# A change to a kernel

A Trainium2 kernel in Tile. Each change is traced through the code before it is run; then its result is given, and at the end why.

## The inputs

From the reference program:

~~~python
D_MODEL = 1024
BATCH = 1
SEQ = 512
DEPTH = 1
CONV_WIDTH = D_MODEL // 2
CONV_KERNEL = 31
N_HEADS = 8
HEAD_DIM = 64
ATT_WIDTH = N_HEADS * HEAD_DIM
N_BRANCH = 2
D_FF = -(-8 * D_MODEL // (3 * 256)) * 256
IN_COLS = 2 * CONV_WIDTH + 3 * ATT_WIDTH + N_BRANCH * D_MODEL
Q_BLOCK = 128
EPS = 1e-6
RET_HEADS = 8
RET_HEAD_DIM = 64
RET_WIDTH = RET_HEADS * RET_HEAD_DIM
RET_CHUNK = 128
MLA_HEADS = 8
MLA_NOPE_DIM = 64
MLA_ROPE_DIM = 32
MLA_V_DIM = 64
MLA_Q_RANK = 256
MLA_KV_RANK = 128
MLA_WIDTH = MLA_HEADS * MLA_V_DIM
MIX_WIDTH = RET_WIDTH + MLA_WIDTH
IN_WIDTH = 4 * RET_WIDTH + MLA_Q_RANK + MLA_KV_RANK + MLA_ROPE_DIM
D_FF_2 = 2816
CONV_WIDTH_2 = 3
ROPE_BASE = 10000.0
_drawn_inputs = setup_inputs
def setup_inputs(seed=0):
    out = dict(first_inputs(seed))
    for name, value in second_inputs(seed + 1).items():
        if name != "x":
            out[name + "_2"] = value
    return out
def setup_inputs(seed=0):
    import zlib
    import numpy as np
    out = dict(_drawn_inputs(seed))
    spreads = {}
    factors = {'pre_mix_g': 3.869,
     'post_mix_g': 3.693,
     'pre_ffn_g': 3.872,
     'post_ffn_g': 5.016,
     'conv_b': 4.258,
     'conv_ln_g': 6.907,
     'conv_ln_b': 7.653,
     'attn_norm_w_2': 3.933,
     'ret_gn_w_2': 8.0,
     'mla_q_norm_w_2': 8.0,
     'mla_kv_norm_w_2': 8.0,
     'ffn_norm_w_2': 13.995,
     'conv_b_2': 27.351,
     'final_norm_w_2': 8.355}
    for name, (base, spread) in spreads.items():
        noise = np.random.default_rng([zlib.crc32(name.encode()), seed]).standard_normal(out[name].shape)
        drawn = base * np.exp(spread * noise) if base else spread * noise
        out[name] = __import__('jax').numpy.asarray(drawn.astype(out[name].dtype))
    for name, factor in factors.items():
        out[name] = (out[name] * factor).astype(out[name].dtype)
    return out
~~~

## The kernel

This version passes the check below. Parts that the changes do not touch are left out, as marked.

~~~python
from contextlib import ExitStack
import numpy as np
import concourse.bass as bass
import concourse.tile as tile
from concourse import mybir
F32 = mybir.dt.float32
F32R = mybir.dt.float32r
BF16 = mybir.dt.bfloat16
I32 = mybir.dt.int32
AF = mybir.ActivationFunctionType
ALU = mybir.AluOpType
AX = mybir.AxisListType
PSUM = bass.MemoryType.PSUM
D = 1024
S = 512
KB = 8
NT = 4
NH = 8
DFF = 2816
NF = DFF // 128
TAPS = 31
EPS = 1e-6
NEG = -1e30
PI = float(np.float32(np.pi))
TWO_PI = 2.0 * np.pi
INV_FREQ = [float.fromhex(t) for t in """
# ... lines 27 to 35 left out
VEC = (
# ... lines 37 to 41 left out
VOFF = {}
NVEC = 0
# ... lines 44 to 46 left out
ROWS = ("post_mix_g", "ga1", "post_ffn_g", "ga2", "final_norm_w_2")
C_ID, C_STRICT, C_CAUSAL, C_KDEC, C_QDEC, C_FREQ = 0, 128, 256, 384, 416, 448
NCONST = 480
ORDER = (
# ... lines 51 to 54 left out
STICK_FILL = (
# ... lines 56 to 58 left out
WIN_OF = {"q": 8, "k": 12}
ORDER += [("win", 8), ("win", 12)]
for _f in STICK_FILL:
    ORDER += [(n, m) if n == "gate" else ("win", WIN_OF[n] + m) for n, m in _f]
for _p in range(4):
    ORDER += [("gate", 2 * _p), ("gate", 2 * _p + 1), ("cout", _p), ("aout", _p)]
# ... lines 65 to 69 left out
for _g in (1, 0, 2):
    ORDER += [("win2", 4 * _g + i) for i in range(4)]
ORDER += [("rg", 0), ("rg", 1), ("uq", 0), ("uq", 1), ("ukv", 0), ("rg", 2), ("rg", 3)]
ORDER += [("wo2", k) for k in range(8)]
for _m in range(NF):
    ORDER += [("up", _m), ("up", NF + _m)]
ORDER += [("down", k) for k in range(NF)]
AOFF = (0, 512, 896, 1152)
AGRP = ((0,), (1,), (2, 3))
NST = 2
def build(tc, nc, a, stop=None):
    stacks = []
    def pool(name, bufs=1, side="left", **kw):
        s = ExitStack()
        p = s.enter_context(tc.tile_pool(name=name, bufs=bufs, side=side, reuse_waits="tile", **kw))
        stacks.append(s)
        return p, s
    def close(*ss):
        for s in ss:
            s.close()
    def finish():
        for s in reversed(stacks):
            s.close()
    def dumpit(name, ap):
        if name in a:
            nc.sync.dma_start(out=a[name], in_=ap)
# ... lines 96 to 101 left out
    def pt():
        ps_t = psT.tile([128, 512], F32, tag="t", name="ps_t")
        return ps_t
    def pp():
        ps_p = psP.tile([128, 512], F32, tag="p", name="ps_p")
        return ps_p
    vec = const.tile([128, NVEC], F32)
    cst = const.tile([128, NCONST], F32)
    identb = const.tile([128, 128], BF16)
    strictb = const.tile([128, 128], BF16)
    causalb = const.tile([128, 128], BF16)
    ones = const.tile([128, 128], F32)
    mhalf = const.tile([128, 8], F32)
    eps1k = const.tile([128, 1], F32)
    zero = const.tile([128, 1], F32)
    halfpi = const.tile([128, 1], F32)
    cact = const.tile([128, 8], F32)
    adab1 = const.tile([128, 48], F32)
    modA = const.tile([128, 2, 8], F32)
    modB = const.tile([128, 2, 8], F32)
    an32 = const.tile([128, 16], F32)
    lat = const.tile([128, 3], F32)
    cos2 = const.tile([128, NT, 64], F32)
    sin2 = const.tile([128, NT, 64], F32)
    cosp = const.tile([128, NT, 32], F32)
    sinp = const.tile([128, NT, 32], F32)
    hh = hpool.tile([128, KB, S], F32R)
    hl = hpool.tile([128, KB, S], F32R)
    ident = cst[:, C_ID:C_ID + 128]
    def vcol(name, i):
        o = VOFF[name] + i
        return vec[:, o:o + 1]
    class W:
        nxt = 0
        got = 0
        ready = {}
        count = 0
        pool_lo = staticmethod(lambda n: True)
    def emit_slab():
        key = ORDER[W.nxt]
        W.nxt += 1
        src = a["w_" + key[0]][key[1]]
        n = src.shape[1]
        w_st = ring.tile([128, 1024], F32, tag="st", bufs=NST, name="w_st")
        w_hi = ring.tile([128, 1024], F32R, tag="hi", bufs=4, name="w_hi")
        w_lo = ring.tile([128, 1024], F32R, tag="lo", bufs=4, name="w_lo")
        nc.sync.dma_start(out=w_st[:, :n], in_=src)
        nc.scalar.copy(w_hi[:, :n], w_st[:, :n])
        W.count += 1
        lo_of(w_lo[:, :n], w_st[:, :n], w_hi[:, :n], nc.gpsimd if W.pool_lo(W.count) else nc.vector)
        W.ready[key] = (w_hi, w_lo)
    def prefetch(n):
        while W.nxt < min(len(ORDER), W.got + n):
            emit_slab()
    def slab(key, ahead=2):
        assert ORDER[W.got] == key, (ORDER[W.got], key)
        W.got += 1
        if W.nxt < W.got:
            emit_slab()
        prefetch(ahead)
        return W.ready.pop(key)
    def mm3(out, lh, ll, rh, rl, start, stop):
        nc.tensor.matmul(out=out, lhsT=lh, rhs=rh, start=start, stop=False)
        nc.tensor.matmul(out=out, lhsT=lh, rhs=rl, start=False, stop=False)
        nc.tensor.matmul(out=out, lhsT=ll, rhs=rh, start=False, stop=stop)
    def lo_of(out, src, hi, eng=None):
        (eng or nc.vector).tensor_tensor(out=out, in0=src, in1=hi.bitcast(F32), op=ALU.subtract)
    def mtile(ps, w, rh, rl, nk, width, c0=0, t0=0, t1=S):
        wh, wl = w
        for k in range(nk):
            c = k * width + c0
            mm3(
                ps[:, t0:t1], wh[:, c:c + 128], wl[:, c:c + 128],
                rh[:, k, t0:t1], rl[:, k, t0:t1], k == 0, k == nk - 1,
            )
    def transposes(ps, srcs):
        for j, s in enumerate(srcs):
            r = s.shape[1]
            nc.tensor.transpose(out=ps[:r, j * 128:(j + 1) * 128], in_=s, identity=ident)
    def rstd(ss0, ss1, n_eps):
        q = sm.tile([128, 1], F32, tag="q", name="q")
        if ss1 is None:
            nc.vector.tensor_tensor(out=q, in0=ss0, in1=n_eps, op=ALU.add)
        else:
            nc.vector.scalar_tensor_tensor(
                out=q, in0=ss0, scalar=ss1, in1=n_eps, op0=ALU.add, op1=ALU.add
            )
        r = sm.tile([128, 1], F32, tag="r", name="r")
        nc.gpsimd.tensor_tensor(out=r, in0=q, in1=mhalf[:, 0:1], op=ALU.pow)
        return r
    def sumsq(src, jp):
        ss = sm.tile([128, 1], F32, tag="ss", name="ss")
        junk = jp.tile([128, 1024], BF16, tag="junk", name="junk", bufs=1)
        n = src.shape[1]
        nc.scalar.activation(out=junk[:, :n], in_=src, func=AF.Square, accum_out=ss)
        return ss
    def norm_of(x_t, jp, xn):
        r = rstd(sumsq(x_t, jp), None, eps1k)
        nc.vector.tensor_scalar(out=xn, in0=x_t, scalar1=r, scalar2=None, op0=ALU.mult)
    def evac_h(ps, kb, t0, n, sc, bi, ep):
        dh = hh[:, kb, t0:t0 + n]
        dl = hl[:, kb, t0:t0 + n]
        if bi is None:
            nc.scalar.activation(out=dh, in_=ps, func=AF.Identity, scale=sc)
            nc.vector.scalar_tensor_tensor(
                out=dl, in0=ps, scalar=sc, in1=dh.bitcast(F32), op0=ALU.mult, op1=ALU.subtract
            )
        else:
            nc.scalar.activation(out=dh, in_=ps, func=AF.Identity, scale=sc, bias=bi)
            hf = ep.tile([128, 512], F32, tag="hf", name="hf", bufs=2)
            nc.vector.tensor_scalar(
                out=hf[:, :n], in0=ps, scalar1=sc, scalar2=bi, op0=ALU.mult, op1=ALU.add
            )
            lo_of(dl, hf[:, :n], dh, nc.gpsimd)
    def to_h(xns, t0, scale, bias, ep):
        n = len(xns) * 128
        for kb in range(KB):
            ps = pt()
            transposes(ps, [xn[:, kb * 128:(kb + 1) * 128] for xn in xns])
            evac_h(ps[:, :n], kb, t0, n, scale(kb), bias(kb) if bias else None, ep)
    def gemm_tok(keys, operand, ncols, resident, seg=1):
        halves = (ncols + 511) // 512
        w = ncols // halves
        banks = {}
        for tt in range(NT):
            for hf in range(halves):
                banks[tt, hf] = (pt if tt == 0 and halves == 2 else pp)()
        nk = len(keys)
        ws = {}
        def run(ks, tts, hfs=range(halves)):
            for kk in ks:
                wh, wl = ws[kk]
                for j in range(seg):
                    rh, rl = operand(kk * seg + j)
                    for tt in tts:
                        hs = slice(tt * 128, tt * 128 + 128)
                        for hf in hfs:
                            c = j * ncols + hf * w
                            mm3(
                                banks[tt, hf][:, :w], rh[:, hs], rl[:, hs], wh[:, c:c + w], wl[:, c:c + w],
                                kk == 0 and j == 0, kk == nk - 1 and j == seg - 1,
                            )
        for kk in range(nk - resident):
            ws[kk] = slab(keys[kk])
            run([kk], range(NT))
        tail = range(nk - resident, nk)
        for kk in tail:
            ws[kk] = slab(keys[kk], 2 if kk < nk - 1 else 0)
        for tt in range(NT):
            for hf in range(halves):
                run(tail, (tt,), (hf,))
            if tt == NT - 1:
                prefetch(2)
            yield tt, banks
    def h_operand(k):
        return hh[:, k, :], hl[:, k, :]
    def update(banks, tt, x_in, x_out, grow, bp):
        if grow is None:
            for hf in range(2):
                cs = slice(512 * hf, 512 * hf + 512)
                nc.vector.tensor_tensor(out=x_out[:, cs], in0=banks[tt, hf], in1=x_in[:, cs], op=ALU.add)
            return
        r = rstd(sumsq(banks[tt, 0], bp), sumsq(banks[tt, 1], bp), eps1k)
        for hf in range(2):
            cs = slice(512 * hf, 512 * hf + 512)
            y = bp.tile([128, 512], F32, tag="y", name="y", bufs=2)
            nc.vector.scalar_tensor_tensor(
                out=y, in0=banks[tt, hf], scalar=r, in1=grow[:, cs], op0=ALU.mult, op1=ALU.mult
            )
            (nc.vector if hf == 0 else nc.gpsimd).tensor_tensor(
                out=x_out[:, cs], in0=x_in[:, cs], in1=y, op=ALU.add
            )
    def boundary(gen, x_in, x_out, grow, scale, bias, bp, after=None):
        xns = []
        for tt, banks in gen:
# ... lines 277 to 280 left out
            xn = bp.tile([128, D], F32, tag="xn", name="xn", bufs=3)
# ... lines 282 to 286 left out
    class ADA:
        pool, tag, bufs = ring, "st", NST
    def ada_acc(chunk, ap_):
        accs = []
        for hf in range(2):
            ad = ADA.pool.tile([128, 4, 256], F32, tag=ADA.tag, bufs=ADA.bufs, name="ad")
            nc.sync.dma_start(out=ad, in_=a["ada"][chunk][:, 4 * hf:4 * hf + 4, :])
            accs.append((ad, ap_.tile([128, 256], F32, tag=f"acc{hf}", name="acc", bufs=1)))
        for b in range(4):
            for hf, (ad, acc) in enumerate(accs):
                sc = cact[:, 4 * hf + b:4 * hf + b + 1]
                if b == 0:
                    nc.vector.tensor_scalar(out=acc, in0=ad[:, b, :], scalar1=sc, scalar2=None, op0=ALU.mult)
                else:
                    nc.vector.scalar_tensor_tensor(
                        out=acc, in0=ad[:, b, :], scalar=sc, in1=acc, op0=ALU.mult, op1=ALU.add
# ... lines 303 to 308 left out
        ps = pt()
# ... lines 310 to 321 left out
    def ga_row(i, grow, ap_, q, gp=None):
        cs = slice(q * 256, (q + 1) * 256)
        gr = (gp or ap_).tile([128, 2, 256], F32, tag="gr", name="gr", bufs=1)
        for j in range(2):
# ... lines 326 to 329 left out
        ps = pt()
# ... lines 331 to 342 left out
    cacc = endp.tile([128, 4, S], F32)
    of = endp.tile([128, 4, S], F32)
    gat = endp.tile([128, 8, S], F32)
# ... lines 346 to 348 left out
    xs = xin.tile([128, NT, D], F32)
    pos = xin.tile([128, NT], I32)
    for tt in range(NT):
        (nc.scalar if tt % 2 else nc.sync).dma_start(out=xs[:, tt, :], in_=a["x"][tt * 128:(tt + 1) * 128, :])
    nc.gpsimd.dma_start(out=cst, in_=a["const"])
    nc.gpsimd.dma_start(out=pos, in_=a["positions"])
    nc.scalar.activation(out=cact, in_=vec[:, 0:8], func=AF.Silu)
    for _n in ("pre_mix_g", "pre_ffn_g"):
        _o = VOFF[_n]
# ... lines 358 to 378 left out
    def rotary():
        posf = xin.tile([128, NT], F32)
        ang = xin.tile([128, NT, 32], F32)
        rn = xin.tile([128, NT, 32], F32)
# ... lines 383 to 403 left out
        nc.vector.tensor_scalar(out=ang, in0=ang, scalar1=PI, scalar2=-PI, op0=ALU.min, op1=ALU.max)
        nc.scalar.activation(out=sin2[:, :, 32:64], in_=ang, func=AF.Sin)
        nc.scalar.activation(out=rn, in_=ang, func=AF.Abs)
        nc.scalar.activation(out=cos2[:, :, 0:32], in_=rn, func=AF.Sin, scale=-1.0, bias=halfpi)
        nc.vector.tensor_copy(cos2[:, :, 32:64], cos2[:, :, 0:32])
        nc.vector.tensor_scalar(
# ... lines 410 to 414 left out
        nc.vector.tensor_copy(sinp[:, :, 16:32], sin2[:, :, 32:64:2])
    glu_ps = [pp() for _ in range(6)]
    ADA.pool, ADA.tag, ADA.bufs = adp, "ad", 6
    for kb in range(KB):
        ada_cols(0, kb, "pre_mix_g", accp)
        ps = pt()
        transposes(ps, [xs[:, tt, kb * 128:(kb + 1) * 128] for tt in range(NT)])
        evac_h(ps, kb, 0, S, modA[:, 0, kb:kb + 1], modB[:, 0, kb:kb + 1], adp)
        wh, wl = slab(("glu", kb))
        for j in range(6):
            mm3(
                glu_ps[j], wh[:, j * 128:(j + 1) * 128], wl[:, j * 128:(j + 1) * 128],
                hh[:, kb, :], hl[:, kb, :], kb == 0, kb == KB - 1,
            )
    ADA.pool, ADA.tag, ADA.bufs = ring, "st", NST
    rotary()
    close(adp_s, xin_s)
    dumpit("d_h", hh.bitcast(F32))
    vpool, v_s = pool("vpool")
    v1 = vpool.tile([128, NT, NH, 128], F32R)
    cpool, c_s = pool("cpool")
    upad = cpool.tile([128, 4, TAPS - 1 + S], F32)
# ... lines 437 to 440 left out
    def glu_evac(m, val, gate):
        sg = etmp.tile([128, S], F32, tag="sg", name="sg")
        nc.scalar.activation(out=sg, in_=gate, func=AF.Sigmoid)
        nc.vector.tensor_tensor(out=upad[:, m, TAPS - 1:], in0=sg, in1=val, op=ALU.mult)
    def conv_all():
        for m0 in (0, 2):
            for j in range(TAPS):
                for m in (m0, m0 + 1):
                    if j == 0:
# ... lines 450 to 452 left out
                        )
                    else:
                        nc.vector.scalar_tensor_tensor(
                            out=cacc[:, m, :], in0=upad[:, m, j:j + S], scalar=vcol("conv_w", 4 * j + m),
                            in1=cacc[:, m, :], op0=ALU.mult, op1=ALU.add,
                        )
                if j % 3 == 2:
                    yield
        for tt in range(NT):
            ps = pt()
            transposes(ps, [cacc[:, m, tt * 128:(tt + 1) * 128] for m in range(4)])
            st = sm.tile([128, 6], F32, tag="bst", name="st")
            mv = sm.tile([128, 2], F32, tag="bmv", name="mv")
            nc.vector.bn_stats(out=st, in_=ps)
            nc.vector.bn_aggr(out=mv, in_=st)
            q = sm.tile([128, 1], F32, tag="q", name="q")
            nc.vector.tensor_scalar(out=q, in0=mv[:, 1:2], scalar1=EPS, scalar2=None, op0=ALU.add)
            r = sm.tile([128, 1], F32, tag="r", name="r")
            nc.gpsimd.tensor_tensor(out=r, in0=q, in1=mhalf[:, 0:1], op=ALU.pow)
            nc.vector.tensor_scalar(
                out=upad[:, tt, TAPS - 1:], in0=ps, scalar1=mv[:, 0:1], scalar2=r, op0=ALU.subtract, op1=ALU.mult
            )
            yield
        for m in range(4):
            ps = pt()
            transposes(ps, [upad[:, tt, TAPS - 1 + m * 128:TAPS - 1 + (m + 1) * 128] for tt in range(NT)])
            s = etmp.tile([128, S], F32, tag="sg", name="s")
            nc.scalar.activation(
                out=s, in_=ps, func=AF.Sigmoid, scale=vcol("conv_ln_g", m), bias=vcol("conv_ln_b", m)
            )
            nc.vector.tensor_scalar(
                out=cacc[:, m, :], in0=ps, scalar1=vcol("conv_ln_g", m), scalar2=vcol("conv_ln_b", m),
                op0=ALU.mult, op1=ALU.add,
            )
            nc.gpsimd.tensor_tensor(out=cacc[:, m, :], in0=cacc[:, m, :], in1=s, op=ALU.mult)
            yield
    for m in range(3):
        glu_evac(m, glu_ps[m], glu_ps[3 + m])
    val = pp()
    mtile(val, slab(("win", 3)), hh, hl, KB, 128)
    gate = pp()
    mtile(gate, slab(("win", 7)), hh, hl, KB, 128)
    glu_evac(3, val, gate)
    conv = conv_all()
    def step(g, n=1):
        for _ in range(n):
            next(g, None)
    def evac_v(ps, vt):
        src = (ps if len(ps.shape) == 3 else ps.rearrange("p (h e) -> p h e", e=64))
        nc.scalar.copy(vt[:, :, 0:64], src)
        lo_of(vt[:, :, 64:128], src, vt[:, :, 0:64])
# ... lines 504 to 507 left out
    def halves_of(b):
        return slice(64 * b, 64 * b + 64), slice(64 - 64 * b, 128 - 64 * b)
    def evac_stat(ps, p):
        t = []
        for b in range(2):
            st = p.tile([128, S], F32R, tag=f"st{b}", name=f"st{b}")
            o, z = halves_of(b)
            nc.scalar.copy(st[o], ps[o])
            lo_of(st[z], ps[o], st[o])
            t.append(st)
        return t
    def evac_mov(ps, p):
        t = []
        ml = p.tile([128, S], F32R, tag="ml", name="ml")
        for b in range(2):
            mt = p.tile([128, S], F32R, tag=f"mv{b}", name=f"mv{b}")
            o, z = halves_of(b)
            nc.scalar.copy(mt[o], ps[o])
            nc.scalar.copy(mt[z], ps[o])
            lo_of(ml[o], ps[o], mt[o])
            t.append(mt)
        return t, ml
    def a_tiles(p):
        ah, al = {}, {}
        for g, n in enumerate((512, 384, 384)):
            ah[g] = p.tile([128, n], F32R, tag=f"ah{g}", name="ah", bufs=2)
            al[g] = p.tile([128, n], F32R, tag=f"al{g}", name="al", bufs=2)
        return ah, al
    def a_slice(at, kb, c0, n):
        g = min(kb, 2)
        c = (256 if kb == 3 else 0) + c0
        return at[g][:, c:c + n]
    def a_transposes(blocks, p):
        ah, al = a_tiles(p)
        for g, grp in enumerate(AGRP):
            ps = pt()
            srcs = [blocks[i][:, kb * 128:(kb + 1) * 128] for kb in grp for i in range(kb, NT)]
            transposes(ps, srcs)
            n = 128 * len(srcs)
            nc.scalar.copy(ah[g][:, :n], ps[:, :n])
            lo_of(al[g][:, :n], ps[:, :n], ah[g][:, :n])
        return ah, al
    def av(vt, h, at, bank=pt):
        ps = bank()
        for kb in range(NT):
            n = S - kb * 128
            for j in range(2):
                nc.tensor.matmul(
                    out=ps[:, kb * 128:S], lhsT=vt(kb, h), rhs=a_slice(at[j], kb, 0, n),
                    start=(kb == 0 and j == 0), stop=(kb == NT - 1 and j == 1),
                )
        return ps
    def combine(ps, h, dst, p):
        o, z = halves_of(h % 2)
        part = p.tile([128, S], F32, tag="part", name="part", bufs=1)
        nc.scalar.copy(part[o], ps[z])
        nc.vector.tensor_tensor(out=dst[o], in0=ps[o], in1=part[o], op=ALU.add)
    def stick_head(h):
        p, b = divmod(h, 2)
        o, _ = halves_of(b)
        qs, ks, kl = qk[p]
        blocks = []
        for i in range(NT):
            n = (i + 1) * 128
            qb = slice(i * 128, n)
            z = pp()
            nc.tensor.matmul(out=z[:, :n], lhsT=qs[b][:, qb], rhs=ks[b][:, :n], start=True, stop=False)
            nc.tensor.matmul(out=z[:, :n], lhsT=qs[b][o, qb], rhs=kl[o, :n], start=False, stop=False)
            nc.tensor.matmul(out=z[:, qb], lhsT=identb, rhs=strictb, start=False, stop=True)
            sp = apool.tile([128, n], F32, tag=f"sp{i}", name="sp")
            kp = apool.tile([128, S], F32, tag="kp", name="kp")
            nc.scalar.activation(out=kp[:, :n], in_=z[:, :n], func=AF.Sigmoid, scale=-0.125)
            nc.scalar.activation(out=sp, in_=z[:, :n], func=AF.Sigmoid, scale=0.125)
            nc.vector.tensor_tensor_scan(
                out=kp[:, :n][:, ::-1], data0=kp[:, :n][:, ::-1], data1=zero.broadcast_to([128, n]),
                initial=1.0, op0=ALU.mult, op1=ALU.add,
            )
            (nc.gpsimd if h < 6 else nc.vector).tensor_tensor(
                out=sp[:, 0:n - 1], in0=sp[:, 0:n - 1], in1=kp[:, 1:n], op=ALU.mult
            )
            blocks.append(sp)
        yield
        at = a_transposes(blocks, apool)
        yield
        combine(av(lambda kb, h: v1[:, kb, h, :], h, at), h, of[:, p, :], apool)
        yield
    def pipeline(heads, order, between):
        n = len(heads)
        for t in range(n + len(order) - 1):
            for s in order:
                if 0 <= t - s < n:
                    next(heads[t - s])
            between(t)
    def gate_tile(m):
        g = pp()
        mtile(g, slab(("gate", m)), hh, hl, KB, 128)
        return g
    qk = {}
    def qk_tile(n, p):
        ps = pp()
        mtile(ps, slab(("win", WIN_OF[n] + p)), hh, hl, KB, 128)
        if n == "q":
            qk[p] = (evac_stat(ps, qkp),)
        else:
            qk[p] += evac_mov(ps, qkp)
    def stick_between(t):
        for n, m in STICK_FILL[t] if t < len(STICK_FILL) else ():
            if n == "gate":
                g = gate_tile(m)
                nc.scalar.activation(out=gat[:, m - 8, :], in_=g, func=AF.Sigmoid)
            else:
                qk_tile(n, m)
            step(conv, 3)
        if t >= 5:
            ada_cols(1, t - 5, "pre_ffn_g", accp)
# ... lines 623 to 627 left out
    close(a_s, qk_s, e_s, c_s, v_s)
    W.pool_lo = lambda n: False
    mpool, m_s = pool("mpool", side="right")
    mh = mpool.tile([128, KB, S], F32R)
    ml_ = mpool.tile([128, KB, S], F32R)
    spl, spl_s = pool("spl")
    u2h = spl.tile([128, 4, S], F32R)
    u2l = spl.tile([128, 4, S], F32R)
    oh = spl.tile([128, 4, S], F32R)
    ol = spl.tile([128, 4, S], F32R)
    mtmp, mt_s = pool("mtmp", 4)
    grow_p, _gs = pool("growp", side="right")
    ADA.pool, ADA.tag, ADA.bufs = mtmp, "ad", 2
    grow1 = grow_p.tile([128, D], F32)
    for p in range(4):
        gs = []
        for j in range(2):
            g = gate_tile(2 * p + j)
            sg = endp.tile([128, S], F32, tag="sg", name="sg", bufs=2) if p == 0 else mtmp.tile(
                [128, S], F32, tag="sg", name="sg"
            )
            nc.scalar.activation(out=sg, in_=g, func=AF.Sigmoid)
            gs.append(sg)
        if p == 0:
            for m in range(4):
                nc.scalar.copy(u2h[:, m, :], cacc[:, m, :])
                lo_of(u2l[:, m, :], cacc[:, m, :], u2h[:, m, :])
                nc.scalar.copy(oh[:, m, :], of[:, m, :])
                lo_of(ol[:, m, :], of[:, m, :], oh[:, m, :])
        cw = slab(("cout", p))
        for j in range(2):
            yc = pp()
            mtile(yc, cw, u2h, u2l, 4, 256, c0=128 * j)
            nc.vector.tensor_tensor(out=gs[j], in0=gs[j], in1=yc, op=ALU.mult)
        aw = slab(("aout", p))
        for j in range(2):
            m = 2 * p + j
            ya = pp()
            mtile(ya, aw, oh, ol, 4, 256, c0=128 * j)
            nc.vector.tensor_tensor(out=gat[:, m, :], in0=gat[:, m, :], in1=ya, op=ALU.mult)
            nc.gpsimd.tensor_tensor(out=gs[j], in0=gs[j], in1=gat[:, m, :], op=ALU.add)
            nc.scalar.copy(mh[:, m, :], gs[j])
            lo_of(ml_[:, m, :], gs[j], mh[:, m, :])
        for kb in ((5, 6), (7,), (), ())[p]:
            ada_cols(1, kb, "pre_ffn_g", accp)
        for q in ((0,), (1, 2), (3,), ())[p]:
            ga_row(0, grow1, accp, q, mtmp)
    dumpit("d_m", mh.bitcast(F32))
    ADA.pool, ADA.tag, ADA.bufs = ring, "st", NST
    close(mt_s, spl_s, endp_s)
    xpool, x_s = pool("xp")
    x1 = xpool.tile([128, NT, D], F32)
    nc.sync.dma_start(out=x1, in_=a["x"].rearrange("(t p) d -> p t d", p=128))
    bp, bp_s = pool("bp1")
    gen = gemm_tok([("wo", k) for k in range(8)], lambda k: (mh[:, k, :], ml_[:, k, :]), D, 4)
    x1t = lambda tt: x1[:, tt, :]
    boundary(
        gen, x1t, x1t, grow1, lambda kb: modA[:, 1, kb:kb + 1], lambda kb: modB[:, 1, kb:kb + 1], bp
    )
    dumpit("d_x1", x1)
    dumpit("d_h2", hh.bitcast(F32))
    close(bp_s, _gs, m_s)
    if stop == "wo":
        return finish()
    def ffn_in(tag, evac, extra=None, split=None):
        first = []
        for m in range(2):
            first.append((pp(), slab((tag, m)), pp(), slab((tag, NF + m), 2 - m)))
        for t0 in (0, 256):
            for g, wg, u, wu in first:
                mtile(g, wg, hh, hl, KB, 128, 0, t0, t0 + 256)
                mtile(u, wu, hh, hl, KB, 128, 0, t0, t0 + 256)
        for m, (g, _, u, _) in enumerate(first):
            evac(m, g, u)
        for m in range(2, NF):
            if extra:
                extra(m)
            if m >= NF - 4:
                split(m - NF + 4)
            g = pp()
            mtile(g, slab((tag, m)), hh, hl, KB, 128)
            u = pp()
            mtile(u, slab((tag, NF + m)), hh, hl, KB, 128)
            evac(m, g, u)
    def g_operand(gf, gp):
        made = {}
        def get(k):
            if k not in made:
                gh = gp.tile([128, S], F32R, tag="gh", name="gh", bufs=6)
                gl = gp.tile([128, S], F32R, tag="gl", name="gl", bufs=6)
                nc.scalar.copy(gh, gf[:, k, :])
                lo_of(gl, gf[:, k, :], gh)
                made[k] = (gh, gl)
            return made[k]
        return get
    gpool, g_s = pool("gpool")
    gf = gpool.tile([128, NF, S], F32)
    grow2 = gpool.tile([128, D], F32)
    g1 = g_operand(gf, gpool)
    ftmp, f_s = pool("ftmp", 2)
    def evac1(m, g, u):
        sg = ftmp.tile([128, S], F32, tag="sg", name="sg")
        nc.scalar.activation(out=sg, in_=g, func=AF.Silu)
        nc.vector.tensor_tensor(out=gf[:, m, :], in0=sg, in1=u, op=ALU.mult)
    ad2, ad2_s = pool("ad2")
    ffn_in("fin", evac1, lambda m: ga_row(1, grow2, ad2, m // 4 - 1) if m in (4, 8, 12, 16) else None, g1)
    close(ad2_s, f_s)
    bp, bp_s = pool("bp2")
    gen = gemm_tok([("fout", k) for k in range(NF)], g1, D, 4)
    x2d = nc.dram_tensor("x2_spill", [S, D], F32, kind="Internal").ap()
    def spill(tt, xo):
        nc.gpsimd.dma_start(out=x2d[tt * 128:(tt + 1) * 128, :], in_=xo)
    boundary(gen, x1t, x1t, grow2, lambda kb: an32[:, kb:kb + 1], None, bp, after=spill)
    dumpit("d_x2", x1)
    close(bp_s, g_s, x_s)
# ... lines 743 to 745 left out
    kpe = lp.tile([128, NT, 1, 32], F32)
    of2 = lp.tile([128, 4, S], F32)
    rgt = lp.tile([128, 4, S], F32)
    vv, vv_s = pool("vv", 3, side="right")
    rp, rp_s = pool("rp", side="right")
    def v_quad():
        v_q = vv.tile([128, NT, 4, 128], F32R, tag="v", name="v_q")
        return v_q
    v3 = [v_quad() for _ in range(2)]
    cTh = rp.tile([128, 3, S], F32R)
    cTl = rp.tile([128, 3, S], F32R)
    rt, rt_s = pool("rt", 2, side="right")
    rqk, rqk_s = pool("rqk", side="right")
    rq = rqk.tile([128, NT, 512], F32)
    rk = rqk.tile([128, NT, 512], F32)
    def rope(dst, src, tc_, ts_, n, half, p, add_eng):
        sw = p.tile([128, n, 2 * half], F32, tag=f"sw{n * half}", name="sw", bufs=2)
        d2 = 2 * half
        nc.vector.tensor_tensor(
            out=sw[:, :, 0:half], in0=src[:, :, half:d2], in1=ts_[:, None, 0:half].broadcast_to([128, n, half]),
            op=ALU.mult,
        )
        nc.vector.tensor_tensor(
            out=sw[:, :, half:d2], in0=src[:, :, 0:half], in1=ts_[:, None, half:d2].broadcast_to([128, n, half]),
            op=ALU.mult,
        )
        nc.vector.tensor_tensor(
            out=dst, in0=src, in1=tc_[:, None, :].broadcast_to([128, n, d2]), op=ALU.mult
        )
        add_eng.tensor_tensor(out=dst, in0=dst, in1=sw, op=ALU.add)
    cp, cp_s = pool("cp")
    cT = cp.tile([128, NT, 384], F32)
    epsq = cp.tile([128, 2], F32)
    nc.vector.memset(epsq[:, 0:1], 256 * EPS)
    nc.vector.memset(epsq[:, 1:2], 128 * EPS)
    for tt, banks in gemm_tok([("c2", i) for i in range(4)], h_operand, 416, 4, seg=2):
        b = banks[tt, 0]
        for j, (c0, c1) in enumerate(((0, 256), (256, 384))):
            r = rstd(sumsq(b[:, c0:c1], cp), None, epsq[:, j:j + 1])
            nc.vector.tensor_scalar(out=cT[:, tt, c0:c1], in0=b[:, c0:c1], scalar1=r, scalar2=None, op0=ALU.mult)
        rope(
            kpe[:, tt], b[:, 384:416].rearrange("p (h e) -> p h e", h=1), cosp[:, tt], sinp[:, tt], 1, 16, cp,
            nc.vector,
        )
    def win2_group(gi):
        return gemm_tok([("win2", 4 * gi + i) for i in range(4)], h_operand, 512, 2, seg=2)
    def tok_rope(gen, dst):
        for tt, banks in gen:
            src = banks[tt, 0].rearrange("p (h e) -> p h e", e=64)
            rope(
                dst[:, tt, :].rearrange("p (h e) -> p h e", e=64), src, cos2[:, tt], sin2[:, tt], NH, 32, cp,
                nc.gpsimd,
            )
    tok_rope(win2_group(1), rk)
    for kb in range(3):
        ps = pt()
        transposes(ps, [cT[:, tt, kb * 128:(kb + 1) * 128] for tt in range(NT)])
        sc = lat[:, kb:kb + 1]
        nc.scalar.activation(out=cTh[:, kb, :], in_=ps, func=AF.Identity, scale=sc)
        nc.vector.scalar_tensor_tensor(
            out=cTl[:, kb, :], in0=ps, scalar=sc, in1=cTh[:, kb, :].bitcast(F32), op0=ALU.mult, op1=ALU.subtract
# ... lines 807 to 809 left out
    def ret_stack(p):
        ps = pt()
        transposes(ps, [rk[:, tt, p * 128:(p + 1) * 128] for tt in range(NT)])
        ks = evac_stat(ps, rt)
        ps = pt()
        transposes(ps, [rq[:, tt, p * 128:(p + 1) * 128] for tt in range(NT)])
        rstk[p] = (ks,) + evac_mov(ps, rt)
    gen = win2_group(2)
    def evac_v3(t):
        tt, banks = t
        for j in range(2):
            evac_v(banks[tt, 0][:, 256 * j:256 * j + 256], v3[j][:, tt])
# ... lines 822 to 828 left out
    def ret_head(h):
        p, b = divmod(h, 2)
        o, _ = halves_of(b)
        ks, qs, ql = rstk[p]
        ah, al = a_tiles(rt)
        for kb in range(NT):
            n = S - kb * 128
            js = slice(kb * 128, (kb + 1) * 128)
            z = pp()
            nc.tensor.matmul(out=z[:, :n], lhsT=ks[b][:, js], rhs=qs[b][:, kb * 128:], start=True, stop=False)
            nc.tensor.matmul(out=z[:, :n], lhsT=ks[b][o, js], rhs=ql[o, kb * 128:], start=False, stop=True)
            sc = cst[:, C_KDEC + kb * 8 + h:C_KDEC + kb * 8 + h + 1]
            dh = a_slice(ah, kb, 0, n)
            dl = a_slice(al, kb, 0, n)
            nc.scalar.activation(out=dh, in_=z[:, :n], func=AF.Identity, scale=sc)
            nc.vector.scalar_tensor_tensor(
                out=dl, in0=z[:, :n], scalar=sc, in1=dh.bitcast(F32), op0=ALU.mult, op1=ALU.subtract
            )
            for d in (dh, dl):
                nc.gpsimd.affine_select(
                    out=d[:, 0:128], in_=d[:, 0:128], pattern=[[1, 128]], compare_op=ALU.is_ge, fill=0.0,
                    base=0, channel_multiplier=-1,
                )
        yield
        combine(av(lambda kb, h: v3[h // 4][:, kb, h % 4, :], h, (ah, al)), h, of2[:, p, :], rt)
        yield
    def group_norm(p):
        ps = pt()
        transposes(ps, [of2[:, p, tt * 128:(tt + 1) * 128] for tt in range(NT)])
        src = ps.rearrange("p (g e) -> p g e", e=64)
        mu = sm.tile([128, 8], F32, tag="mu", name="mu", bufs=2)
        nc.vector.tensor_reduce(out=mu, in_=src, axis=AX.X, op=ALU.add)
        nc.vector.tensor_scalar(out=mu, in0=mu, scalar1=1.0 / 64.0, scalar2=None, op0=ALU.mult)
        xc = gn.tile([128, 8, 64], F32, tag="xc", name="xc")
        nc.vector.tensor_tensor(out=xc, in0=src, in1=mu[:, :, None].broadcast_to([128, 8, 64]), op=ALU.subtract)
        sq = gn.tile([128, 8, 64], F32, tag="sq", name="sq")
        nc.scalar.activation(out=sq, in_=xc, func=AF.Square)
        va = sm.tile([128, 8], F32, tag="va", name="va", bufs=2)
        nc.vector.tensor_reduce(out=va, in_=sq, axis=AX.X, op=ALU.add)
        qd = cst[:, C_QDEC + 8 * p:C_QDEC + 8 * p + 8]
        nc.vector.tensor_tensor(out=va, in0=va, in1=qd, op=ALU.mult)
        nc.vector.tensor_tensor(out=va, in0=va, in1=qd, op=ALU.mult)
        nc.vector.tensor_scalar(out=va, in0=va, scalar1=1.0 / 64.0, scalar2=EPS, op0=ALU.mult, op1=ALU.add)
        rs = sm.tile([128, 8], F32, tag="rs", name="rs", bufs=2)
        nc.gpsimd.tensor_tensor(out=rs, in0=va, in1=mhalf, op=ALU.pow)
        nc.vector.tensor_tensor(out=rs, in0=rs, in1=qd, op=ALU.mult)
        nc.vector.tensor_tensor(out=xc, in0=xc, in1=rs[:, :, None].broadcast_to([128, 8, 64]), op=ALU.mult)
        yield
        ps = pt()
        transposes(ps, [xc[:, 2 * tt:2 * tt + 2, :].rearrange("p g e -> p (g e)") for tt in range(NT)])
        nc.vector.scalar_tensor_tensor(
            out=rgt[:, p, :], in0=ps, scalar=vcol("ret_gn_w_2", p), in1=rgt[:, p, :], op0=ALU.mult, op1=ALU.mult
        )
    def rg_tile(m):
        g = pp()
        mtile(g, slab(("rg", m)), hh, hl, KB, 128)
        nc.scalar.activation(out=rgt[:, m, :], in_=g, func=AF.Silu)
    lat_ = {}
    def open_latent():
        close(rqk_s)
        mla, lat_["mla_s"] = pool("mla")
        lat_["q"] = mla.tile([128, NT, NH, 96], F32, name="qtok")
        lat_["k"] = mla.tile([128, NT, NH, 96], F32, name="ktok")
        lat_["v"] = [v_quad() for _ in range(2)]
        lat_["mtp"], lat_["mtp_s"] = pool("mtp", 2)
    def latent_tile(tt):
        qtok, ktok, v2, mtp = (lat_[n] for n in ("q", "k", "v", "mtp"))
        if tt == 0:
            lat_["uq"] = [slab(("uq", 0), 1), slab(("uq", 1), 1)]
            lat_["uk"] = slab(("ukv", 0), 1)
        uq, uk = lat_["uq"], lat_["uk"]
        hs = slice(tt * 128, (tt + 1) * 128)
        nc.gpsimd.tensor_copy(ktok[:, tt, :, 64:96], kpe[:, tt].broadcast_to([128, NH, 32]))
        for hf in range(2):
            ps = pp()
            cs = slice(384 * hf, 384 * hf + 384)
            for k in range(2):
                mm3(ps[:, :384], cTh[:, k, hs], cTl[:, k, hs], uq[k][0][:, cs], uq[k][1][:, cs], k == 0, k == 1)
            src = ps[:, :384].rearrange("p (h e) -> p h e", e=96)
            dst = qtok[:, tt, 4 * hf:4 * hf + 4, :]
            nc.scalar.copy(dst[:, :, 0:64], src[:, :, 0:64])
            rope(dst[:, :, 64:96], src[:, :, 64:96], cosp[:, tt], sinp[:, tt], 4, 16, mtp, nc.gpsimd)
            ps = pp()
            cs = slice(512 * hf, 512 * hf + 512)
            mm3(ps, cTh[:, 2, hs], cTl[:, 2, hs], uk[0][:, cs], uk[1][:, cs], True, True)
            src = ps.rearrange("p (h e) -> p h e", e=128)
            nc.scalar.copy(ktok[:, tt, 4 * hf:4 * hf + 4, 0:64], src[:, :, 0:64])
            evac_v(src[:, :, 64:128], v2[hf][:, tt])
    gns = [group_norm(p) for p in range(4)]
    NORM_AT = ((4, 6), (6, 8), (9, 11), (11, 13))
    def norm_between(t):
        for g, at in zip(gns, NORM_AT):
            if t in at:
                next(g, None)
    def ret_between(t):
        if t % 2 == 0 and t // 2 + 1 < 4:
            ret_stack(t // 2 + 1)
        if t in (1, 3):
            rg_tile(t // 2)
        if t == 4:
            open_latent()
        if t >= 5:
            latent_tile(t - 5)
        norm_between(t)
    pipeline([ret_head(h) for h in range(NH)], (1, 0), ret_between)
    close(rt_s, rp_s)
    qtok, ktok, v2, mla_s = (lat_[n] for n in ("q", "k", "v", "mla_s"))
    close(lat_["mtp_s"])
    mt, mt_s = pool("mt", 2)
    def mla_head(h):
        tr = []
        for j, src in enumerate((qtok, ktok)):
            ps = pp()
            transposes(ps, [src[:, tt, h, :] for tt in range(NT)])
            th = mt.tile([128, S], F32R, tag=f"th{j}", name="th")
            tl = mt.tile([128, S], F32R, tag=f"tl{j}", name="tl")
            nc.scalar.copy(th[:96], ps[:96])
            lo_of(tl[:96], ps[:96], th[:96])
            tr += [th, tl]
        qh, ql, kh, kl = tr
        yield
        blocks = []
        for i in range(NT):
            n = (i + 1) * 128
            qb = slice(i * 128, n)
            z = pp()
            mm3(z[:, :n], qh[:96, qb], ql[:96, qb], kh[:96, :n], kl[:96, :n], True, False)
            nc.tensor.matmul(out=z[:, qb], lhsT=identb, rhs=causalb, start=False, stop=True)
            nm = sm.tile([128, 1], F32, tag="nm", name="nm")
            nc.vector.tensor_reduce(out=nm, in_=z[:, :n], axis=AX.X, op=ALU.max, negate=True)
            sp = mt.tile([128, n], F32, tag=f"sp{i}", name="sp")
            l = sm.tile([128, 1], F32, tag="l", name="l")
            nc.scalar.activation(out=sp, in_=z[:, :n], func=AF.Exp, bias=nm, accum_out=l)
            rl = sm.tile([128, 1], F32, tag="rl", name="rl")
            nc.vector.reciprocal(out=rl, in_=l)
            nc.gpsimd.tensor_tensor(out=sp, in0=sp, in1=rl.broadcast_to([128, n]), op=ALU.mult)
            blocks.append(sp)
        yield
        at = a_transposes(blocks, mt)
        yield
        p = h // 2
        if h % 2 == 0:
            opair[p] = mt.tile([128, S], F32, tag="op", name="opr", bufs=2)
        combine(av(lambda kb, h: v2[h // 4][:, kb, h % 4, :], h, at, pp), h, opair[p], mt)
        if h % 2 == 1:
            nc.scalar.copy(hh[:, 4 + p, :], opair[p])
            lo_of(hl[:, 4 + p, :], opair[p], hh[:, 4 + p, :])
        yield
    opair = {}
    MLA_ORDER = (3, 1, 0, 2)
    def mla_between(t):
        if t < 2:
            rg_tile(2 + t)
        norm_between(t + 9)
        if t >= 3 and t < 7:
            p = t - 3
            nc.scalar.copy(hh[:, p, :], rgt[:, p, :])
            lo_of(hl[:, p, :], rgt[:, p, :], hh[:, p, :], nc.gpsimd)
    pipeline([mla_head(h) for h in range(NH)], MLA_ORDER, mla_between)
    dumpit("d_ret", hh[:, 0:4, :].bitcast(F32))
    dumpit("d_mla", hh[:, 4:8, :].bitcast(F32))
    close(mt_s, mla_s, gn_s, lp_s, vv_s)
    x3p, x3_s = pool("x3p")
    x3 = x3p.tile([128, NT, D], F32)
    nc.gpsimd.dma_start(out=x3, in_=x2d.rearrange("(t p) d -> p t d", p=128))
    x3t = lambda tt: x3[:, tt, :]
    bp, bp_s = pool("bp3")
    gen = gemm_tok([("wo2", k) for k in range(8)], h_operand, D, 4)
    boundary(gen, x3t, x3t, None, lambda kb: an32[:, 8 + kb:9 + kb], None, bp)
    dumpit("d_x3", x3)
    close(bp_s)
    if stop == "x3":
        return finish()
    gpool, g_s = pool("gpool2")
    gf = gpool.tile([128, NF, S], F32)
    fnw = gpool.tile([128, D], F32)
    nc.gpsimd.dma_start(out=fnw, in_=a["rows"][4:5, :].broadcast_to([128, D]))
    nc.gpsimd.tensor_scalar(out=fnw, in0=fnw, scalar1=32.0, scalar2=0.0, op0=ALU.mult, op1=ALU.add)
    g2 = g_operand(gf, gpool)
    ftmp, f_s = pool("ftmp2", 2)
    def evac2(m, g, u):
        cs = []
        for j, ps in enumerate((g, u)):
            f = NF * j + m
            c = ftmp.tile([128, S], F32, tag=f"c{j}", name="c")
            nc.scalar.activation(
                out=c, in_=ps, func=AF.Identity, scale=vcol("conv_w_2", 2 * 2 * NF + f), bias=vcol("conv_b_2", f)
            )
            for t in (1, 0):
                d = 2 - t
                nc.vector.scalar_tensor_tensor(
                    out=c[:, d:], in0=ps[:, 0:S - d], scalar=vcol("conv_w_2", t * 2 * NF + f), in1=c[:, d:],
                    op0=ALU.mult, op1=ALU.add,
                )
            cs.append(c)
        sg = ftmp.tile([128, S], F32, tag="sg", name="sg")
        nc.scalar.activation(out=sg, in_=cs[0], func=AF.Silu)
        nc.vector.tensor_tensor(out=gf[:, m, :], in0=sg, in1=cs[1], op=ALU.mult)
    ffn_in("up", evac2, None, g2)
# ... lines 1028 to 1030 left out
    for tt, banks in gen:
        x_t = x3[:, tt, :]
        ss = []
        for hf in range(2):
            cs = slice(512 * hf, 512 * hf + 512)
            nc.vector.tensor_tensor(out=x_t[:, cs], in0=banks[tt, hf], in1=x_t[:, cs], op=ALU.add)
            ss.append(sumsq(x_t[:, cs], bp))
        r = rstd(ss[0], ss[1], eps1k)
        ot = bp.tile([128, D], F32, tag="ot", name="ot", bufs=2)
        for hf in range(2):
            cs = slice(512 * hf, 512 * hf + 512)
            nc.vector.scalar_tensor_tensor(
                out=ot[:, cs], in0=x_t[:, cs], scalar=r, in1=fnw[:, cs], op0=ALU.mult, op1=ALU.mult
            )
            (nc.sync if hf else nc.scalar).dma_start(out=a["out"][tt * 128:(tt + 1) * 128, cs], in_=ot[:, cs])
    finish()
def _slab_t(w, tiles):
    k, n = w.shape
    w4 = w.reshape(k // 128, 128, n // 128, 128)
    return np.ascontiguousarray(w4.transpose(2, 1, 0, 3)[tiles]).reshape(len(tiles), 128, k)
def _slab_k(w, seg):
    k, n = w.shape
    return np.ascontiguousarray(w.reshape(k // (128 * seg), seg, 128, n).transpose(0, 2, 1, 3)).reshape(
        k // (128 * seg), 128, seg * n
    )
def _cols(v):
    v = np.asarray(v)
    return np.ascontiguousarray(v.reshape(-1, 128).T)
# ... lines 1059 to 1116 left out
def kernel(**inputs):
# ... lines 1118 to 1122 left out
    for n, v in arrays.items():
        aps[n] = nc.dram_tensor("in_" + n, v.shape, mybir.dt.from_np(v.dtype), kind="ExternalInput").ap()
    aps["out"] = nc.dram_tensor("out_0", (S, D), F32, kind="ExternalOutput").ap()
# ... lines 1126 to 1130 left out
~~~

## The check

Each version is built for the chip and then run in the instruction-level simulator with its race detector on. The run must end, and the outputs must be finite and agree with the reference within bounds. A version can fail by a data race, a semaphore race, a deadlock, NaN or inf, wrong values, a read of memory that it has not written, or a refusal by the build. The simulator fills memory that was never written with NaN and refuses most reads of bytes that still belong to an earlier tile. Tile gives a tile its slot at its first write; tiles of one tag take their slots in the order in which the code first writes them, while other ready work may be reordered; a deadlock over slots is found when the kernel is built.

## Change 1, to the kernel above

~~~diff
--- before.py
+++ after.py
@@ -879,10 +879,16 @@
         nc.vector.scalar_tensor_tensor(
             out=rgt[:, p, :], in0=ps, scalar=vcol("ret_gn_w_2", p), in1=rgt[:, p, :], op0=ALU.mult, op1=ALU.mult
         )
-    def rg_tile(m):
-        g = pp()
-        mtile(g, slab(("rg", m)), hh, hl, KB, 128)
-        nc.scalar.activation(out=rgt[:, m, :], in_=g, func=AF.Silu)
+    def rg_tiles():
+        for m in range(4):
+            w = slab(("rg", m))
+            for t0 in (0, 256):
+                g = pp()
+                ts = slice(t0, t0 + 256)
+                mtile(g, w, hh, hl, KB, 128, 0, t0, t0 + 256)
+                nc.scalar.activation(out=rgt[:, m, ts], in_=g[:, ts], func=AF.Silu)
+                yield
+    rg = rg_tiles()
     lat_ = {}
     def open_latent():
         close(rqk_s)
@@ -915,7 +921,7 @@
             nc.scalar.copy(ktok[:, tt, 4 * hf:4 * hf + 4, 0:64], src[:, :, 0:64])
             evac_v(src[:, :, 64:128], v2[hf][:, tt])
     gns = [group_norm(p) for p in range(4)]
-    NORM_AT = ((4, 6), (6, 8), (9, 11), (11, 13))
+    NORM_AT = ((4, 6), (6, 8), (9, 11), (11, 16))
     def norm_between(t):
         for g, at in zip(gns, NORM_AT):
             if t in at:
@@ -923,8 +929,8 @@
     def ret_between(t):
         if t % 2 == 0 and t // 2 + 1 < 4:
             ret_stack(t // 2 + 1)
-        if t in (1, 3):
-            rg_tile(t // 2)
+        if t < 4:
+            step(rg)
         if t == 4:
             open_latent()
         if t >= 5:
@@ -967,23 +973,18 @@
         at = a_transposes(blocks, mt)
         yield
         p = h // 2
-        if h % 2 == 0:
-            opair[p] = mt.tile([128, S], F32, tag="op", name="opr", bufs=2)
-        combine(av(lambda kb, h: v2[h // 4][:, kb, h % 4, :], h, at, pp), h, opair[p], mt)
-        if h % 2 == 1:
-            nc.scalar.copy(hh[:, 4 + p, :], opair[p])
-            lo_of(hl[:, 4 + p, :], opair[p], hh[:, 4 + p, :])
+        combine(av(lambda kb, h: v2[h // 4][:, kb, h % 4, :], h, at, pp), h, of2[:, p, :], mt)
         yield
-    opair = {}
-    MLA_ORDER = (3, 1, 0, 2)
+    MLA_ORDER = (0, 1, 3, 2)
     def mla_between(t):
-        if t < 2:
-            rg_tile(2 + t)
+        if t < 8 and t % 2 == 0:
+            step(rg)
         norm_between(t + 9)
-        if t >= 3 and t < 7:
-            p = t - 3
-            nc.scalar.copy(hh[:, p, :], rgt[:, p, :])
-            lo_of(hl[:, p, :], rgt[:, p, :], hh[:, p, :], nc.gpsimd)
+        if t >= 8:
+            for p in ((0, 1), (2, 3), (4, 5, 6, 7))[t - 8]:
+                src = rgt[:, p, :] if p < 4 else of2[:, p - 4, :]
+                nc.scalar.copy(hh[:, p, :], src)
+                lo_of(hl[:, p, :], src, hh[:, p, :], nc.gpsimd if p % 2 else nc.vector)
     pipeline([mla_head(h) for h in range(NH)], MLA_ORDER, mla_between)
     dumpit("d_ret", hh[:, 0:4, :].bitcast(F32))
     dumpit("d_mla", hh[:, 4:8, :].bitcast(F32))
~~~

### Trace

**Step 1. The hunks.**
- `rg_tile(m)` becomes the generator `rg_tiles()`. It takes eight `pp` banks of 256 used columns instead of four of 512, holds a slab over two steps, and writes `rgt[:, m, ts]` by halves.
- `NORM_AT` for p=3 goes from (11, 13) to (11, 16).
- `ret_between` steps `rg` at t=0..3.
- `mla_head` drops `opair` (tag "op" in `mt`), and `combine` writes `of2[:, p, :]`.
- `MLA_ORDER` goes from (3, 1, 0, 2) to (0, 1, 3, 2).
- `mla_between` steps `rg` at t=0, 2, 4, 6. All copies into `hh`/`hl` move to t=8, 9, 10, with sources `rgt` and `of2`.

**Step 2. Does the generator yield the right number of times, with slabs in ORDER?**
Four m times two halves gives eight yields.
- `if t < 4: step(rg)` gives m=0 at t=0 (cols 0..255) and t=1 (256..511), then m=1 at t=2 and t=3.
- In `pipeline` the MLA loop has 8+4-1 = 11 trips, and `t < 8 and t % 2 == 0` gives m=2 at t=0 and 2, m=3 at t=4 and 6.

All eight are taken. The slab requests run rg0, rg1 (ret t=0, 2), uq0, uq1, ukv (latent at t=5), rg2, rg3 (mla t=0, 4). That is `[("rg", 0), ("rg", 1), ("uq", 0), ("uq", 1), ("ukv", 0), ("rg", 2), ("rg", 3)]`. The assert in `slab` holds.

**Step 3. Can a held slab lose its ring slot, or block one?**
"hi" and "lo" have 4 slots. In rotation: rg0=a, rg1=b, uq0=c, uq1=d, ukv=a, rg2=b, rg3=c, wo2_0=d, wo2_1=a.
- `slab(rg0)` at t=0 prefetches as far as uq0. `slab(rg1)` at t=2 goes as far as uq1.
- ukv into a needs rg0 finished, which it is at t=1 in code order. It is first emitted at t=5.
- rg2 into b is emitted by `slab(("ukv", 0), 1)` at t=5; rg1's last use is t=3.
- rg3 into c and wo2_0 into d are emitted at mla t=0; uq0 and uq1 are last read in `latent_tile(3)` at ret t=8.
- wo2_1 into a is emitted at mla t=4, after ukv ended.
- rg2 is held from t=0 to t=2 and nothing is emitted into b before `gemm_tok` of wo2.

The win2 slabs come before. `ret_between` does not advance `gen`, and head 0 already needs `v3` at t=1. The lines that drain `gen` (822-828) are left out; the printed pipeline contains no use of it. No tile waits on a later reader.

**Step 4. Is the half-width matmul legal, and is only written PSUM read?**
`mtile(g, w, hh, hl, KB, 128, 0, t0, t0 + 256)` writes `ps[:, t0:t1]` from `rh[:, k, t0:t1]`, both 256 columns, 24 matmuls, start at k=0 and stop at k=7. Each half has its own `pp()` tile, so a start cannot clear the other half's bits; the Trainium skill's PSUM page states that `first_mm` clears the whole 2 KiB bank. The activation reads `g[:, ts]`, exactly the written columns, and writes the same columns of `rgt`. The unwritten half of each bank is never read.

**Step 5. Are both halves of `rgt[:, p]` written before group_norm's second part multiplies by it?**
- p=0: written at ret t=0, 1; second part at 6.
- p=1: written at t=2, 3; second part at 8.
- p=2: written at mla t=0 and 2; second part at t+9=11, so t=2. In `mla_between`, `step(rg)` stands before `norm_between(t + 9)`, so the second half is in code order first. This is the closest margin.
- p=3: written at mla t=4, 6; with (11, 16) the second part is at t=7. The old 13 would have fallen at t=4 with the second half missing, so the moved constant matches.

The dependency on `rgt` is tracked by tile, so code order is kept.

**Step 6. Does p=3's `xc`, now held from t=2 to t=7, collide?**
The `gn` pool's depth is in an omitted line. In the `zip` at t=2, p=2's second part (last reads of its `xc`) comes before p=3's first part, and no later group_norm exists. Even one slot suffices. `rs` is consumed in the first part, so nothing in `sm` is held.

**Step 7. Does MLA overwrite `of2` before the retention result is read?**
Retention head h writes at t=h+1, the last at t=8. group_norm reads `of2[:, p]` in its first part: p=0 at ret 4, p=1 at ret 6, p=2 at mla t=0, p=3 at mla t=2. MLA head h combines at t=h+3: p=0 at mla t=3, p=1 at 5, p=2 at 7, p=3 at 9 and 10. Every read comes earlier in code than the overwrite, and the write-after-read edge is tracked. `combine` writes `dst[o]` with `o` 0..63 for even h and 64..127 for odd, so both halves are filled. `of2` sits in `lp`, closed only after the pipeline.

**Step 8. Does the new order exceed two buffers anywhere?**
At trip t: stage 0 of head t, stage 1 of t-1, stage 3 of t-3, stage 2 of t-2.
- "th0".."tl1": head t writes while head t-1 is still unread; head t-2 was read at t-1. Two live, and `pool("mt", 2)` has two. The old order needed one; the margin is now used up but not passed.
- "sp{i}": head t-1 writes while t-2 waits for stage 2; t-3 was consumed at t-1. Two live.
- "ah"/"al": stage 3 of t-3 reads before stage 2 of t-2 writes. One live.
- "part": within one call.
- PSUM `pp` and `pt` tiles are consumed within their stage.

First trip: only stage 0. t=5: heads 5, 4, 2, 3. Last, t=10: only stage 3 of head 7. No stage reads something another has not yet made: stage 1 of head t-1 uses `tr` from t-1, stage 3 uses `at` from t-1. No cycle over slots results.

**Step 9. Are the `hh` rows overwritten while still needed, or too early from sources?**
The last reader of the old `hh` is rg3's second half at t=6; the first copy is at t=8. Indices `[t - 8]` are 0, 1, 2 for t=8, 9, 10. Rows 0..3 take `rgt`, finished by t=7. Rows 4..7 take `of2[:, 0..3]` at t=10, and `between(t)` runs after the heads, so head 7's combine is already written. Mapping row 4+p to pair p equals the removed code. All eight rows are written once, before `gemm_tok` of wo2 reads them.

**Step 10. Operands of the new copies.**
`lo_of` on GpSimd has `rgt` or `of2`, and `hh`, all SBUF, so the rule that GpSimd cannot reach PSUM is kept. All three start at partition 0, so the Vector engine's different-quadrant hazard in the Trainium skill does not arise. Dtypes match the previous calls: F32 source, F32R hi bitcast, F32R out.

**Step 11. Removed names and space.**
`opair` and `rg_tile` have no remaining printed use; `step` is defined earlier. Dropping "op" frees 2 x 2 KiB per partition, and nothing is added.

**Step 12. Forecast.**
No fault was found. The riskiest new access is the MLA combine into `of2`, closed by group_norm's transposes of `of2[:, 3]` at t=2 against the first write of that pair at t=9. Next is `rgt[:, 2]` at t=2, closed by `step(rg)` preceding `norm_between`. Remaining doubt lies in the exactly full two-slot tags and the omitted lines. The version is expected to pass.

Verdict before the run: it passes the check (chance of passing: 92 in 100).

### Result

The version passed the check.

## Why change 1 passed

A near version read memory that it had not written, or went out of bounds:

~~~text
RuntimeError: Attempt to read data for sbuf tensor rgt_6155 (id: 902) accessed memory that's potentially conflicting with
  - x1_3109 (line 679, 
~~~

From that version to this one:

~~~diff
--- before.py
+++ after.py
@@ -167,7 +167,7 @@
     def lo_of(out, src, hi, eng=None):
         (eng or nc.vector).tensor_tensor(out=out, in0=src, in1=hi.bitcast(F32), op=ALU.subtract)
-    def mtile(ps, w, rh, rl, nk, width, c0=0, t0=0, t1=S, ks=None):
+    def mtile(ps, w, rh, rl, nk, width, c0=0, t0=0, t1=S):
         wh, wl = w
-        for k in ks or range(nk):
+        for k in range(nk):
             c = k * width + c0
             mm3(
@@ -882,10 +882,10 @@
     def rg_tiles():
         for m in range(4):
-            g = pp()
             w = slab(("rg", m))
-            for k0 in range(0, KB, 2):
-                mtile(g, w, hh, hl, KB, 128, ks=range(k0, k0 + 2))
-                if k0 == KB - 2:
-                    nc.scalar.activation(out=rgt[:, m, :], in_=g, func=AF.Silu)
+            for t0 in (0, 256):
+                g = pp()
+                ts = slice(t0, t0 + 256)
+                mtile(g, w, hh, hl, KB, 128, 0, t0, t0 + 256)
+                nc.scalar.activation(out=rgt[:, m, ts], in_=g[:, ts], func=AF.Silu)
                 yield
     rg = rg_tiles()
@@ -922,5 +922,5 @@
             evac_v(src[:, :, 64:128], v2[hf][:, tt])
     gns = [group_norm(p) for p in range(4)]
-    NORM_AT = ((4, 6), (6, 8), (9, 11), (11, 13))
+    NORM_AT = ((4, 6), (6, 8), (9, 11), (11, 16))
     def norm_between(t):
         for g, at in zip(gns, NORM_AT):
@@ -931,5 +931,5 @@
             ret_stack(t // 2 + 1)
         if t < 4:
-            step(rg, 2)
+            step(rg)
         if t == 4:
             open_latent()
@@ -978,5 +978,5 @@
     MLA_ORDER = (0, 1, 3, 2)
     def mla_between(t):
-        if t < 8:
+        if t < 8 and t % 2 == 0:
             step(rg)
         norm_between(t + 9)
~~~

The easiest place to break is the second part of `group_norm(p)`. It reads `in1=rgt[:, p, :]` and writes the product back, so the Silu must have written all 512 columns earlier in code order.

Here p=2 gets its halves at MLA t=0 and t=2. Its second part also falls at t=2, because `norm_between(t + 9)` then passes 11. `step(rg)` stands before that call, so the second half is written first. For p=3 the halves come at t=4 and t=6, and `(11, 16)` puts the second part at t=7.

The near version cut each tile into four k-steps and wrote `rgt` only on the fourth (`if k0 == KB - 2`). With one step per trip, m=2 was written at t=3 and m=3 at t=7, while `(9, 11)` and `(11, 13)` read them at t=2 and t=4. At t=2 nothing had written `rgt[:, 2, :]`. The message says that a read of `rgt` met memory of `x1`, a tile closed earlier. The likely reader is that `scalar_tensor_tensor` for p=2; the message does not name the instruction. The p=3 read at t=4 also precedes its write, at t=7; the message shows one read only.

The deciding rule, that most reads need an earlier write of those bytes by the tile's own code, comes from the check and the message.

On a chip. No chip run of this version is shown, and a pass in the simulator leaves that open.

The trace in hindsight. The forecast was right. Step 5 decided it: it set the trips of the `rgt` writes against the trips of the multiply, called p=2 the closest margin, and showed why 13 could no longer stand and that 16 is late enough. Step 12 ranked the `of2` overwrite first and this read second; the near run failed on the second.

Step 3's draining of `gen` rested on left-out lines; step 6 left the depth of the `gn` pool open, but its argument holds for one slot. The pass settles step 8's full two-slot tags and step 12's remaining doubt for the build and the simulator.

To carry over. When a producer is split into generator steps spread over pipeline trips, tabulate the trip of its last write against the trip of each in-place reader, including which call comes first within a shared trip.
